# A change to a kernel

A Trainium2 kernel in raw Bass. Each change is traced through the code before it is run; then its result is given, and at the end why.

## The inputs

From the reference program:

~~~python
D_MODEL = 1024
BATCH = 1
SEQ = 256
DEPTH = 2
DEC_BATCH = 1
DEC_SEQ = 64
PAST_LEN = 256
CHUNK = 64
Q_BLOCK = 128
EPS = 1e-6
NEG_INF = -1e30
H_A = 4
DK_A = 32
DV_A = 64
GLA_RANK = 16
GLA_TAU = 16.0
H_D = 4
DK_D = 64
DV_D = 128
H_R = 4
DK_R = 64
DV_R = 64
ROPE_BASE = 10000.0
D_FF = 2816
W_GLA = H_A * DV_A
W_DIFF = H_D * DV_D
W_RET = H_R * DV_R
D_MIX = W_GLA + W_DIFF + W_RET
IN_SPLITS = (GLA_RANK, H_A * DK_A, H_A * DK_A, W_GLA, W_GLA,
             2 * H_D * DK_D, 2 * H_D * DK_D, W_DIFF,
             H_R * DK_R, H_R * DK_R, W_RET, W_RET)
D_IN = 3344
kernel_name = 'hymba_gla_diff_retention_macaron_step'
_drawn_inputs = setup_inputs
def setup_inputs(seed: int = 0) -> dict:
    key = jax.random.key(seed)
    ks = jax.random.split(key, 24)
    f32 = jnp.float32
    def nrm(k, shape, scale):
        return jax.random.normal(k, shape, f32) * scale
    def gain(k, shape):
        return 1.0 + 0.05 * jax.random.normal(k, shape, f32)
    return {
        'x_prompt': nrm(ks[0], (BATCH, SEQ, D_MODEL), 1.0),
        'x_sample': nrm(ks[1], (DEC_BATCH, DEC_SEQ, D_MODEL), 1.0),
        'cache_diff_k': nrm(ks[2], (DEPTH, DEC_BATCH, PAST_LEN, H_D, 2 * DK_D), 1.0),
        'cache_diff_v': nrm(ks[3], (DEPTH, DEC_BATCH, PAST_LEN, H_D, DV_D), 1.0),
        'state_gla': nrm(ks[4], (DEPTH, DEC_BATCH, H_A, DK_A, DV_A), 1.0),
        'state_ret': nrm(ks[5], (DEPTH, DEC_BATCH, H_R, DK_R, DV_R), 1.0),
        'ffn1_norm_pre': gain(ks[6], (DEPTH, D_MODEL)),
        'ffn1_w_up': nrm(ks[7], (DEPTH, D_MODEL, 2 * D_FF), D_MODEL ** -0.5),
        'ffn1_w_down': nrm(ks[8], (DEPTH, D_FF, D_MODEL), D_FF ** -0.5),
        'ffn1_norm_post': gain(ks[9], (DEPTH, D_MODEL)),
        'mix_norm_pre': gain(ks[10], (DEPTH, D_MODEL)),
        'w_in': nrm(ks[11], (DEPTH, D_MODEL, D_IN), D_MODEL ** -0.5),
        'w_gla_a2': nrm(ks[12], (DEPTH, GLA_RANK, H_A * DK_A), GLA_RANK ** -0.5),
        'b_gla_a': nrm(ks[13], (DEPTH, H_A * DK_A), 0.1),
        'gla_norm': gain(ks[14], (DEPTH, H_A, DV_A)),
        'diff_lambda': nrm(ks[15], (DEPTH, 4, DK_D), 0.1),
        'diff_subln': gain(ks[16], (DEPTH, DV_D)),
        'ret_norm': gain(ks[17], (DEPTH, H_R, DV_R)),
        'w_out': nrm(ks[18], (DEPTH, D_MIX, D_MODEL), D_MIX ** -0.5),
        'mix_norm_post': gain(ks[19], (DEPTH, D_MODEL)),
        'ffn2_norm_pre': gain(ks[20], (DEPTH, D_MODEL)),
        'ffn2_w_up': nrm(ks[21], (DEPTH, D_MODEL, 2 * D_FF), D_MODEL ** -0.5),
        'ffn2_w_down': nrm(ks[22], (DEPTH, D_FF, D_MODEL), D_FF ** -0.5),
        'ffn2_norm_post': gain(ks[23], (DEPTH, D_MODEL)),
    }
def setup_inputs(seed=0):
    import zlib
    import numpy as np
    out = dict(_drawn_inputs(seed))
    spreads = {}
    factors = {'diff_lambda': 3.473}
    for name, (base, spread) in spreads.items():
        noise = np.random.default_rng([zlib.crc32(name.encode()), seed]).standard_normal(out[name].shape)
        drawn = base * np.exp(spread * noise) if base else spread * noise
        out[name] = jnp.asarray(drawn.astype(out[name].dtype))
    for name, factor in factors.items():
        out[name] = (out[name] * factor).astype(out[name].dtype)
    return out
~~~

## The kernel

This version passes the check below. Parts that the changes do not touch are left out, as marked.

~~~python
from contextlib import ExitStack
import numpy as np
import concourse.bass as bass
from concourse import mybir
F32 = mybir.dt.float32
F32R = mybir.dt.float32r
U8 = mybir.dt.uint8
ACT = mybir.ActivationFunctionType
ALU = mybir.AluOpType
AX = mybir.AxisListType
P = 128
DEPTH, D, D_FF, D_IN = 2, 1024, 2816, 3344
T_P, T_S, PAST = 256, 64, 256
T = T_P + T_S
KD = D // P
KF = D_FF // P
TOK = (0, 128, 192)
EPS = 1e-6
RANK, H, DK_A, DV_A, DK_D, DV_D, DK_R, DV_R = 16, 4, 32, 64, 64, 128, 64, 64
# ... lines 20 to 25 left out
N_UP, N_DOWN, N_MIX, N_OUT = 2 * KF, 3 * KD, 27, KD
U_F1, U_MIX = 0, N_UP + N_DOWN
U_OUT = U_MIX + N_MIX
U_F2 = U_OUT + N_OUT
UNITS = U_F2 + N_UP + N_DOWN
SLOTS = 6
X_IN_BANK = (4, 5, 7)
X_BANK, Y_BANK = (0, 1, 4, 5, 7, 6), (0, 1, 4, 5, 7, 2)
G_F1, G_MIX = 0, KF + KD
G_OUT = G_MIX + N_MIX
G_F2 = G_OUT + N_OUT
GROUPS = G_F2 + KF + KD
GQ, GK, GV, RQ, RK, RV, GR, RG = 0, 1, 2, 4, 6, 8, 22, 24
# ... lines 39 to 41 left out
W_IN_TILE = (0, 1, 2, 3, 18, 19, 20, 21, 22, 23, 6, 10, 14, 7, 11, 15, 8, 12, 16, 9, 13, 17, 4, 5, 24, 25)
# ... lines 43 to 46 left out
LEVELS = (128, 64, 32, 16, 8, 4, 2, 1, 0)
SPLITS = DKK + DV + (GV, GV + 1, RV, RV + 1)
ATT = [(h, b) for h in range(H) for b in range(3)]
KEYS = (1, 2, 3)
# ... lines 51 to 88 left out
def milestones():
    pe, act, dve, pool = [], [], [], []
    for kind, *arg in SCHEDULE:
# ... lines 92 to 95 left out
        elif kind in ("tok", "ret_kt"):
# ... lines 97 to 117 left out
            dve += ["q_start", "k_end"]
        elif kind == "ketok":
            pe.append("ketok")
            act.append("ketok")
# ... lines 122 to 128 stand in the diff
            pe.append(f"ret_mu{n}")
            dve.append(f"ret_xc{n}")
        elif kind == "ret_dec":
            dve.append("ret_dec")
# ... lines 133 to 136 left out
        elif kind == "att_a":
            dve.append(f"att_a{n}")
        elif kind == "att_t":
            pe.append(f"att_t{n}")
            act.append(f"att_t{n}")
        elif kind == "att_o":
# ... lines 143 to 148 stand in the diff
            pe.append(f"ms_{n}")
        elif kind == "root":
            act.append(f"sqrt_{n}")
            dve.append(f"inv_{n}")
        elif kind == "gates":
            act.append("gates")
        elif kind == "spread":
            pe.append(f"spread{n}")
# ... lines 157 to 167 stand in the diff
        at[name] = (sum(x.shape[1] for x in parts), a.shape[1])
        parts.append(a.astype(np.float32))
    r = np.arange(P)
    add("ident", np.eye(P))
    add("ones", np.ones((P, 1)))
    add("eps", np.full((P, 1), EPS))
    lam = 0.8 - 0.6 * np.exp(-0.3 * np.arange(DEPTH))
# ... lines 175 to 191 stand in the diff
    for j in range(2):
        add(f"k_dec{j}", np.exp((last - loc)[None, :] * lg[2 * j + r // 64][:, None]))
    for j in range(2):
        add(f"q_dec{j}", np.exp((np.arange(T_S) + 1.0)[None, :] * lg[2 * j + r // 64][:, None]))
# ... lines 196 to 205 left out
    mean, pick = np.zeros((P, 8, 44)), np.zeros((P, 8, P))
    for q, (c, w) in ROW_AT.items():
        for h in range(w):
            rows = slice(h * P // w, (h + 1) * P // w)
            for g in (0, 32):
# ... lines 211 to 217 stand in the diff
        t = 64 * half[:, None] + np.arange(64)[None, :]
        s = r[:, None]
        m = (s // (2 * c) == t // (2 * c)) & (s % (2 * c) < c) & (t % (2 * c) >= c) if c else s == t
        m = np.concatenate([m, m & (half[:, None] == 1), m], axis=1)
        masks.append(m.reshape(P, -1, 2, c)[:, :, 1, :].reshape(P, -1) if c else m)
    return np.concatenate(parts, axis=1), at, np.concatenate(masks, axis=1).astype(np.uint8)
def build(nc, ins, outs, table_at):
    ctx = ExitStack()
    with ctx:
        def sb(name, shape, dt=F32):
            return ctx.enter_context(nc.sbuf_tensor(name, shape, dt))
        def sem(name):
            return ctx.enter_context(nc.semaphore(name))
        raw0 = (nc.sbuf_base + 31) // 32 * 32
        raw = [sb(f"raw{s}", [P, KD * P]) for s in range(SLOTS)]
        w_h = [sb(f"w_h{s}", [P, KD * P], F32R) for s in range(SLOTS)]
        w_l = [nc.alloc_sbuf_tensor_at(f"w_l{s}", [P, KD * P], F32R, offset=raw0 + s * 4 * KD * P) for s in range(SLOTS)]
# ... lines 235 to 241 stand in the diff
        pick = sb("pick", [P, 8, P], F32R)
        mask = sb("mask", [P, (6 + 2) * 96], U8)
        par = sb("par", [P, DEPTH, PARAMS])
        a2 = sb("a2", [P, DEPTH, P])
# ... lines 246 to 265 left out
        xn_h = place("xn_h", [P, KD, T], F32R)
        xn_l = place("xn_l", [P, KD, T], F32R)
# ... lines 268 to 295 left out
        probs_t = place("probs_t", [P, 3, P])
# ... lines 297 to 319 left out
        ps = ctx.enter_context(nc.psum_tensor("ps", [P, 8, 512], F32))
# ... lines 321 to 325 left out
        def slot(l, u):
            return (l * UNITS + u) % SLOTS
        def C(name):
            a, n = table_at[name]
            return const[:, a:a + n]
# ... lines 331 to 335 left out
        par_loaded, lam_loaded = sem("parameters_loaded"), sem("lambda_and_a2_loaded")
        tables_loaded = sem("tables_loaded")
        pick_loaded = sem("pick_loaded")
# ... lines 339 to 344 stand in the diff
        evac = sem("evac")
        x_new = sem("x_new")
        y_norm = sem("y_norm")
# ... lines 348 to 373 left out
        def mark(who, instruction, name):
            reached[who] = reached[who] % len(MILESTONES[who]) + 1
            assert place_of[who][name] == reached[who], (who, name, MILESTONES[who][reached[who] - 1])
            instruction.then_inc(mix[who], 1)
        def after(e, l, who, name):
            e.wait_ge(mix[who], l * len(MILESTONES[who]) + place_of[who][name])
        def then_pass(e):
# ... lines 381 to 386 stand in the diff
                sp.wait_ge(w_used, l * UNITS + u + 1)
                sp.dma_start(raw[s][:, 0:k * P].rearrange("p (k c) -> p k c", k=k), src).then_inc(raw_in[s], 16)
            def columns(w, l, c, r0=0, r1=D):
                return w[l, r0:r1, c].rearrange("(k p) c -> p k c", p=P)
            def up_pair(l, u0, w_up, q, i):
# ... lines 392 to 404 left out
            for k in range(KD):
# ... lines 406 to 410 left out
                sp.dma_start(raw[k // 2][:, k % 2 * 512:k % 2 * 512 + 512].rearrange("p (g c) -> p g c", g=2), rows[:, :, 0:2 * P]
                             ).then_inc(raw_in[k // 2] if k % 2 else raw_first[k // 2], 16)
            up_pair(0, U_F1, ins["ffn1_w_up"], 2, 0)
            sp.dma_start(const[:, P:FIRST], ins["tables"][:, P:FIRST]).then_inc(first_consts, 16)
            norms = ("ffn1_norm_post", "mix_norm_pre", "mix_norm_post", "ffn2_norm_pre", "ffn2_norm_post")
            for n, name in enumerate(norms):
                r = (n + 1) * DEPTH * KD
                sp.dma_start(par_in[r:r + DEPTH * KD, :], ins[name].rearrange("l (k p) -> (l k) p", p=P)).then_inc(par_loaded, 16)
            sp.dma_start(par_in[ROW_B:ROW_B + DEPTH, :], ins["b_gla_a"]).then_inc(par_loaded, 16)
            sp.dma_start(par_in[ROW_GLA:ROW_GLA + 2 * DEPTH, :], ins["gla_norm"].rearrange("l (j h) v -> (l j) (h v)", j=2)
                         ).then_inc(par_loaded, 16)
            sp.dma_start(par_in[ROW_ATT:ROW_ATT + DEPTH, :], ins["diff_subln"]).then_inc(par_loaded, 16)
            sp.dma_start(par_in[ROW_RET:ROW_RET + 2 * DEPTH, :], ins["ret_norm"].rearrange("l (j h) v -> (l j) (h v)", j=2)
# ... lines 424 to 437 stand in the diff
            for hf in range(2):
                r, c = half(0, hf)
                sp.wait_ge(y_rows, 2 * hf + 1)
                sp.dma_start(outs["y_prompt"][0, r * P:(r + 1) * P, c], x_out[:, r, c]).then_inc(y_stored, 16)
            for hf in range(2):
                r, c = half(2, hf)
                sp.wait_ge(y_last, hf + 1)
                sp.dma_start(outs["y_sample"][0, :, c], x_out[64:128, r, c]).then_inc(y_stored, 16)
# ... lines 446 to 452 left out
        def hi(act, l, u, i=0):
            if u >= UNITS:
                l, u = l + 1, u - UNITS
# ... lines 456 to 469 stand in the diff
                for k in range(1, KD):
                    pool.wait_ge(y_norm, (l * 3 + m) * KD + k + 1)
                    pool.tensor_tensor(x[:, k, :], x[:, k, :], y[:, k, :], ALU.add).then_inc(x_new, 1)
# ... lines 473 to 479 left out
            def dist(l, n):
                c = LEVELS[n]
                cols = slice(0, T_P if c >= 64 else T)
# ... lines 483 to 489 left out
            def qk(l, n):
                cols = slice(0, T_P if LEVELS[n] >= 64 else T)
# ... lines 492 to 497 left out
            pool.memset(a2[:, :, :], 0.0).then_inc(zeroed, 1)
            pool.memset(pick[:, :, :].bitcast(F32), 0.0).then_inc(zeroed, 1)
            for l in range(DEPTH):
                sum_x(l, 0)
                if l == 0:
                    for i in range(PIECES):
                        pool.wait_ge(w_used, SLOTS + 8 + 5 * i)
                        a, b = FIRST + i * (NCONST - FIRST) // PIECES, FIRST + (i + 1) * (NCONST - FIRST) // PIECES
                        pool.dma_start(const[:, a:b], ins["tables"][:, a:b]).then_inc(tables_loaded, 16)
                    pool.wait_ge(zeroed, 2)
                    pool.dma_start(pick[0:44, :, :].rearrange("p a b -> p (a b)"), ins["tables"][0:44, NCONST:]).then_inc(pick_loaded, 16)
                    pool.wait_ge(w_used, SLOTS + 8 + 5 * PIECES)
                    pool.dma_start(mask[:, :], ins["masks"]).then_inc(masks_loaded, 16)
                pool.wait_ge(w_used, SLOTS + l * UNITS + U_MIX)
# ... lines 512 to 524 left out
                for hh in range(2):
                    pool.dma_start(s0_r[64 * hh:64 * hh + 64, :, 64 * hh:64 * hh + 64],
                                   ins["state_ret"][l, 0].rearrange("(j h) d v -> h d j v", j=2)[hh]).then_inc(states_in, 16)
# ... lines 528 to 572 left out
            for hf in range(2):
                r, c = half(2, hf)
                pool.wait_ge(y_scaled, hf + 1)
                pool.tensor_tensor(x_out[:, r, c], x_out[:, r, c], x_in[:, r, c], ALU.add).then_inc(y_last, 1)
# ... lines 577 to 579 left out
        def _(pe):
            pe.sem_inc(w_used, SLOTS)
            def product(out, s, blk, xh, xl, first, last):
                w = slice(blk * P, blk * P + P)
# ... lines 584 to 589 stand in the diff
                    mm = product(ps[:, bank, 0:T], s, k, xh[:, k, :], xl[:, k, :], i == 0, i == KD - 1)
                if k1 == KD:
                    mm.then_inc(w_used, 1)
            def opening_step(l, u0, n, i, order=range(KD), xh=xn_h, xl=xn_l):
                pe.wait_ge(xn_lo, (l * 4 + n) * KD + i + 1)
# ... lines 595 to 601 stand in the diff
                for t in range(OPENING):
                    if t == OPENING - 1:
                        stat_x(l, m)
# ... lines 605 to 611 stand in the diff
            def stat_y(l, m):
                pe.wait_ge(y_acc, (l * 3 + m + 1) * (KD - 1) + 2)
                for i in range(3):
                    pe.matmul(ps_stat[:, i:i + 1], ssum[:, TOK[i]:TOK[i] + P], C("ones")[:, 0:1], start=i == 0, stop=False,
                              skip_group_check=True)
                pe.wait_ge(y_sq, (l * 3 + m + 1) * KD)
                for i in range(3):
                    mm = pe.matmul(ps_stat[:, i:i + 1], sq[1][:, TOK[i]:TOK[i] + P], C("ones")[:, 0:1], start=False, stop=True,
                                   skip_group_check=True)
# ... lines 621 to 630 left out
            def ffn(l, u0, g0, norm, n, m):
                def up_pair(i, q, free):
                    pe.wait_ge(w_lo, 6 * i + (l * UNITS + u0 + 2 * q + 2))
                    if free:
                        pe.wait_ge(evac, 3 * i + (l * GROUPS + g0 + q - 2))
# ... lines 636 to 646 left out
                def down_pair(i):
                    for b in range(2):
                        pe.wait_ge(evac, 2 * i + (l * GROUPS + g0 + KF + b - 1))
                        for t, (a, z_) in enumerate(THIRD):
                            u = u0 + N_UP + 3 * b + t
                            pe.wait_ge(w_lo, 6 * i + (l * UNITS + u + 1))
# ... lines 653 to 655 left out
                            mm.then_inc(w_used, 1)
# ... lines 657 to 659 left out
                if last:
                    pe.wait_ge(evac, l * GROUPS + g0 + KF)
# ... lines 662 to 664 left out
                if last:
                    pe.wait_ge(evac, l * GROUPS + g0 + KF + KD - 1)
                    pe.wait_ge(x_turned, 6)
                    turned(y, Y_BANK, 0, KD - 1, y_turn)
                    pe.wait_ge(evac, l * GROUPS + g0 + KF + KD)
# ... lines 670 to 691 left out
            def first_step(k):
                s = k // 2
                pe.wait_ge(w_hi if k % 2 else first_hi, s + 1)
# ... lines 695 to 697 left out
                pe.wait_ge(w_lo if k % 2 else first_lo, s + 1)
# ... lines 699 to 701 left out
                for t in range(OPENING):
                    mm = pe.matmul(ps[:, t, 0:T], w_h[s][:, first_block(t, k)], xn_l[:, k, :], start=False, stop=k == KD - 1)
                    if k == KD - 1:
                        mm.then_inc(w_used, 1)
            def first_opening():
# ... lines 707 to 713 left out
                pe.transpose(ps_m[:, 2, 0:2 * KD], par_in[0:2 * KD, :], C("ident")[0:2 * KD, 0:2 * KD]).then_inc(par_mm, 1)
# ... lines 715 to 723 left out
                pe.transpose(ps_m[:, 3, 0:ROWS], par_in[0:ROWS, :], C("ident")[0:ROWS, 0:ROWS]).then_inc(par_mm, 1)
# ... lines 725 to 737 left out
            def shared_free(l, kind, n=""):
                i = SHARED.index((kind, n))
                if i:
                    who, name = READER[SHARED[i - 1][0]]
                    after(pe, l, who, f"{name}{SHARED[i - 1][1]}")
                else:
                    pe.wait_ge(evac, l * GROUPS + G_MIX + OPENING)
            def mixer_step(l, kind, n):
                bank3 = ps[:, 3, :]
                if kind == "past":
                    pe.wait_ge(past_in, (l + 1) * 32)
                    pe.wait_ge(evac, l * GROUPS + G_MIX + OPENING + n + 1)
                    for h in range(H):
                        mm = pe.transpose(ps_m[:, n, h * P:(h + 1) * P], kc_raw[:, n, h * P:(h + 1) * P], C("ident"))
                    mark("pe", mm, f"kct{n}")
# ... lines 753 to 759 stand in the diff
                    shared_free(l, kind, n)
                    for i in range(3):
                        mm = pe.transpose(bank3[:, i * P:(i + 1) * P], z[:, PLACE[SPLITS[n]], TOK[i]:TOK[i] + P], C("ident"))
                    mark("pe", mm, f"tok{n}")
                elif kind == "level":
                    if n < 8:
                        after(pe, l, "pool", f"qk{n}")
                    if n:
# ... lines 768 to 774 stand in the diff
                        todo = [(0, 3, 0)]
                    elif n == 1:
                        todo = [(1, 0, 0), (0, 2, 0)]
# ... lines 778 to 794 left out
                elif kind == "gla_state":
# ... lines 796 to 799 left out
                    mark("pe", pe.matmul(ps[:, 4, 256:512], gk_tok[:, 2, :], gv_tok[:, 2, :], start=True, stop=True,
                                         skip_group_check=True), "gla_state")
                elif kind == "gla_o":
# ... lines 803 to 816 stand in the diff
                    shared_free(l, kind, n)
                    q, k = z[:, RQ + n, :], z[:, RK + n, :]
                    for at, w, si, ti, st in ((256, 256, 0, 0, True), (0, 128, P, P, False), (128, 128, TOK[2], TOK[2], False)):
                        for hh, bank in ((0, 3), (1, 7)):
                            r = half_rows(hh)
                            mm = pe.matmul(ps[:, bank, at:at + w], k[r, si:si + P], q[r, ti:ti + w], start=st, stop=at == 128,
                                           skip_group_check=True)
# ... lines 824 to 830 left out
                elif kind == "ret_state":
# ... lines 832 to 834 left out
                    for j in range(2):
                        c = slice(j * P, (j + 1) * P)
                        for i in range(2):
                            pe.matmul(bank3[:, 2 * j * P:(2 * j + 1) * P], rk_tok[:, i, c], rv_tok[:, i, c], start=i == 0, stop=i == 1,
                                      skip_group_check=True)
# ... lines 840 to 850 left out
                elif kind == "att_s":
                    h, b = ATT[n]
                    keys = KEYS[b] * P
                    pe.wait_ge(evac, l * GROUPS + G_MIX + DKK[h] + 2)
# ... lines 855 to 859 left out
                    else:
                        both = qz[:, h % 2, T_P:T + T_S]
                        pe.matmul(ps[:, 4, 0:PAST], both, kc_t[:, h, :], start=True, stop=True, skip_group_check=True)
                        mm = pe.matmul(ps[:, 4, PAST:keys], both, k[:, TOK[2]:T], start=True, stop=True, skip_group_check=True)
                    mark("pe", mm, f"att_s{n}")
                elif kind == "att_t":
                    after(pe, l, "dve", f"att_a{n}")
# ... lines 867 to 887 stand in the diff
                    if n == "a":
                        shared_free(l, kind, n)
                    elif n == "b":
# ... lines 891 to 898 left out
                    else:
                        for i in range(3):
                            mm = pe.matmul(ps[:, STAT_BANK[n], T + i:T + i + 1], z[:, STAT_OF[n], TOK[i]:TOK[i] + P], C("head128"), start=True, stop=True,
                                           skip_group_check=True)
                    mark("pe", mm, f"ms_{n}")
                elif kind == "spread":
# ... lines 905 to 907 left out
                    bank = 4 + j % 2
# ... lines 909 to 915 left out
                elif kind == "out":
                    if n == 0:
                        pe.wait_ge(evac, l * GROUPS + G_MIX + N_MIX)
                        after(pe, l, "act", "tok7")
                    opening_step(l, U_OUT, 2, n, HEAD_ORDER, xw_h, xw_l)
            for l in range(DEPTH):
# ... lines 922 to 925 left out
                for kind, *arg in SCHEDULE:
                    if kind == "part":
                        v, k0, k1 = arg
                        if k0 == 0:
                            pe.wait_ge(w_lo, l * UNITS + U_MIX + v + 1)
                            if G_PRIOR[v] is not None:
                                pe.wait_ge(evac, l * GROUPS + G_MIX + G_PRIOR[v] + 1)
# ... lines 933 to 935 left out
                for v in range(OPENING, N_OUT):
                    pe.wait_ge(w_lo, l * UNITS + U_OUT + v + 1)
                    if v >= 6:
                        pe.wait_ge(evac, l * GROUPS + G_OUT + v - 5)
# ... lines 940 to 945 left out
        def _(act):
            act.dma_start(const[:, 0:P], ins["tables"][:, 0:P]).then_inc(ident_loaded, 16)
            act.dma_start(par_in[0:DEPTH * KD, :], ins["ffn1_norm_pre"].rearrange("l (k p) -> (l k) p", p=P)).then_inc(gain_loaded, 16)
            for c in range(KD // 2):
                cols = slice(2 * c * P, 2 * (c + 1) * P)
                act.dma_start(x_in[64:128, 2, cols], ins["x_sample"][0, :, cols]).then_inc(x_chunk[c], 16)
# ... lines 952 to 954 left out
            def split_hi(l, n, k, src, gain):
                scale = 1.0 if gain is None else gains[l][:, gain, k:k + 1]
                dst = xw_h if gain is None else xn_h
                act.activation(dst[:, k, :], src[:, k, :], ACT.Copy, scale=scale).then_inc(xn_hi, 1)
# ... lines 959 to 991 left out
            def ffn(l, u0, norm, n):
# ... lines 993 to 1030 left out
                if last:
                    for hf in range(2):
                        act.wait_ge(x_turn, hf + 1)
                        for i in range(3):
                            r, c = half(i, hf)
                            act.activation(x_out[:, r, c], ps[:, X_BANK[2 * i + hf], :], ACT.Copy).then_inc(x_turned, 1)
# ... lines 1037 to 1044 left out
            def mixer_step(l, kind, n):
# ... lines 1046 to 1056 left out
                elif kind == "logit":
                    after(act, l, "pe", "logit")
                    mark("act", act.activation(wgt[0][:, :], ps[:, 7, 0:T], ACT.Abs, bias=smalls[l][:, C_BIAS:C_BIAS + 1]), "abs")
                    act.drain()
                    act.activation(wgt[0][:, :], wgt[0][:, :], ACT.Exp, scale=-1.0)
                    act.drain()
# ... lines 1063 to 1078 left out
                elif kind == "gla_keys":
# ... lines 1080 to 1083 left out
                    act.drain()
# ... lines 1085 to 1095 left out
                elif kind == "att_s":
                    b, s = ATT[n][1], n % 2
                    keys = KEYS[b] * P
# ... lines 1099 to 1102 left out
                                           accum_out=tiny[:, 12 + 2 * s + m:13 + 2 * s + m])
                    mark("act", i, f"att_e{n}")
                elif kind == "att_t":
                    keys = KEYS[ATT[n][1]]
# ... lines 1107 to 1114 stand in the diff
                        after(act, l, "pe", f"att_o{n}")
# ... lines 1116 to 1121 stand in the diff
                        act.activation(z[:, 6:8, :], y[:, 6:8, :], ACT.Square)
                        i = act.activation(z[:, 2:4, :], y[:, 2:4, :], ACT.Square)
                    else:
                        i = act.activation(z[:, STAT_OF[n], :], y[:, STAT_OF[n], :], ACT.Square)
# ... lines 1126 to 1130 left out
                elif kind == "gates":
                    act.wait_ge(evac, l * GROUPS + G_MIX + N_MIX)
# ... lines 1133 to 1167 left out
            for hf in range(2):
                r, c = half(2, hf)
                act.wait_ge(y_turn, hf + 1)
                act.activation(x_in[:, r, c], ps[:, Y_BANK[4 + hf], :], ACT.Copy, scale=inv[:, 2:3]).then_inc(y_scaled, 1)
# ... lines 1172 to 1177 left out
        def _(dve):
# ... lines 1179 to 1184 left out
            def first_half_lo(k):
                s, c = k // 2, slice(k % 2 * 512, k % 2 * 512 + 512)
                dve.wait_ge(w_hi if k % 2 else first_hi, s + 1)
                dve.tensor_tensor(w_l[s][:, c], raw[s][:, c], w_h[s][:, c], ALU.subtract).then_inc(w_lo if k % 2 else first_lo, 1)
            def other_params():
# ... lines 1190 to 1192 left out
                                rows[:, 2 * KD:ROW_B].rearrange("p (n l k) -> p n l k", n=5, l=DEPTH))
                for at, r, w in ((C_BIAS, ROW_B, 1), (C_GLA, ROW_GLA, 2), (C_ATT, ROW_ATT, 1), (C_RET, ROW_RET, 2)):
                    i = dve.tensor_copy(par[:, :, 6 * KD + at:6 * KD + at + w],
                                        rows[:, r:r + DEPTH * w].rearrange("p (l w) -> p l w", w=w))
# ... lines 1197 to 1203 stand in the diff
                for l in range(DEPTH):
                    dve.tensor_scalar(smalls[l][:, C_ATT1:C_ATT1 + 1], smalls[l][:, C_ATT:C_ATT + 1],
                                      C("lam")[:, DEPTH + l:DEPTH + l + 1], None, ALU.mult)
                dve.drain()
                dve.tensor_reduce(lam_e[:, :], lam_p[:, :, :], axis=AX.X, op=ALU.add).then_inc(lam_s, 1)
            def lambda_final():
# ... lines 1210 to 1213 left out
                dve.drain()
                for l in range(DEPTH):
                    dve.tensor_tensor(smalls[l][:, C_LAM:C_LAM + 1], smalls[l][:, C_LAM:C_LAM + 1], C("lam")[:, l:l + 1], ALU.add)
                dve.drain()
# ... lines 1218 to 1220 left out
                dve.drain()
# ... lines 1222 to 1235 left out
            def add_first(k):
                dve.tensor_tensor(y[:, k, :], y[:, k, :], ps_rs[:, 0:T], ALU.mult).then_inc(y_norm, 1)
            def post(l, n, norm):
                add_first(0)
                dve.drain()
                dve.tensor_tensor(x[:, 0, :], x[:, 0, :], y[:, 0, :], ALU.add).then_inc(x_new, 1)
# ... lines 1242 to 1247 left out
            def sum_x(l, m):
                dve.wait_ge(sq_x, (l * 3 + m) * KD + 4)
                dve.scalar_tensor_tensor(ssum[:, :], y[:, 0, :], D * EPS / P, y[:, 1, :], ALU.add, ALU.add)
                dve.drain()
                dve.tensor_tensor(ssum[:, :], ssum[:, :], y[:, 2, :], ALU.add)
                dve.drain()
                dve.tensor_tensor(ssum[:, :], ssum[:, :], y[:, 3, :], ALU.add)
                dve.drain()
                dve.wait_ge(x_sum_hi, l * 3 + m + 1)
                dve.tensor_tensor(ssum[:, :], ssum[:, :], ssum_x[:, :], ALU.add).then_inc(x_sum, 1)
            def root_x(l, m):
                dve.wait_ge(x_root, l * 3 + m + 1)
                dve.reciprocal(rs[:, :], sq[0][:, :])
                dve.drain()
# ... lines 1262 to 1350 left out
            def mixer_step(l, kind, n):
# ... lines 1352 to 1366 left out
                elif kind == "level":
# ... lines 1368 to 1372 left out
                    elif n == 1:
                        dve.drain()
# ... lines 1375 to 1378 left out
                    else:
                        dve.drain()
# ... lines 1381 to 1409 left out
                elif kind == "att_s":
                    h, b = ATT[n]
                    keys, s = KEYS[b] * P, n % 2
# ... lines 1413 to 1421 left out
                    dve.drain()
                    mark("dve", dve.tensor_reduce(tiny[:, 8 + 2 * s:8 + 2 * s + maps], pr, axis=AX.X, op=ALU.max, negate=True),
                         f"att_max{n}")
                elif kind == "att_a":
                    b, s = ATT[n][1], n % 2
                    keys = KEYS[b] * P
# ... lines 1428 to 1432 left out
                    dve.drain()
                    if b < 2:
                        p1 = probs[:, s, keys:2 * keys]
                        dve.tensor_scalar(p1, p1, inv_p[:, 1:2], smalls[l][:, C_LAM:C_LAM + 1], ALU.mult, ALU.mult)
                        dve.drain()
                        i = dve.scalar_tensor_tensor(p0, p0, inv_p[:, 0:1], p1, ALU.mult, ALU.subtract)
# ... lines 1439 to 1449 stand in the diff
                elif kind == "ret_dec":
                    dve.drain()
                    for j in range(2):
                        dve.tensor_tensor(q_r[:, j, :], z[:, RQ + j, T_P:T], C(f"q_dec{j}"), ALU.mult)
# ... lines 1454 to 1476 left out
                elif kind == "ret_mu":
                    dve.drain()
                    after(dve, l, "pe", f"ret_mu{n}")
                    mark("dve", dve.tensor_tensor(y[:, 6 + n, :], y[:, 6 + n, :], bank3[:, 0:T], ALU.subtract), f"ret_xc{n}")
                elif kind == "root":
                    after(dve, l, "act", f"sqrt_{n}")
                    if n == "a":
                        dve.reciprocal(inv_a, root_a)
                        dve.drain()
                        dve.memset(inv_2[:, :].bitcast(F32), 0.0)
                        dve.drain()
                        dve.tensor_copy(inv_2[0:44, :], inv_a)
                        dve.drain()
# ... lines 1490 to 1493 left out
                elif kind == "spread":
# ... lines 1495 to 1500 left out
                    if n in (0, 1, 6, 7):
                        dve.drain()
# ... lines 1503 to 1510 left out
            for l in range(DEPTH):
# ... lines 1512 to 1544 left out
                for kind, *arg in SCHEDULE:
                    if kind == "part":
                        v, k0, k1 = arg
# ... lines 1548 to 1577 left out
def kernel(**inputs):
# ... lines 1579 to 1583 left out
    tables, table_at, masks = constants()
    arrays, ins, outs = {}, {}, {}
    for name in _INS + ["tables", "masks"]:
        a = _np.ascontiguousarray(tables if name == "tables" else masks if name == "masks" else inputs[name])
        arrays[f"in_{name}_dram"] = a
        ins[name] = nc.dram_tensor(f"in_{name}_dram", a.shape, _mybir.dt.from_np(a.dtype), kind="ExternalInput").ap()
    for name, shape in _OUTS.items():
        outs[name] = nc.dram_tensor(f"out_{name}_dram", shape, F32, kind="ExternalOutput").ap()
# ... lines 1592 to 1594 left out
~~~

## The check

Each version is built for the chip and then run in the instruction-level simulator with its race detector on. The run must end, and the outputs must be finite and agree with the reference within bounds. A version can fail by a data race, a semaphore race, a deadlock, NaN or inf, wrong values, a read of memory that it has not written, or a refusal by the build. The simulator fills memory that was never written with NaN and refuses most reads of bytes that still belong to an earlier tile.

## Change 1, to the kernel above

~~~diff
--- before.py
+++ after.py
@@ -122,7 +122,9 @@
         elif kind in ("gla_state", "ret_state"):
             pe.append(kind)
             dve.append(kind)
-        elif kind in ("gla_o", "rot", "ret_s", "ret_o"):
+        elif kind == "rot":
+            dve.append(f"rot{n}")
+        elif kind in ("gla_o", "ret_s", "ret_o"):
             pe.append(f"{kind}{n}")
             dve.append(f"{kind}{n}")
         elif kind == "ret_mu":
@@ -143,6 +145,7 @@
             pe.append(f"att_o{n}")
             if n % 3 == 2:
                 act.append(f"att_o{n}")
+                dve.append(f"att_o{n}")
         elif kind == "squares":
             act.append(f"squares_{n}")
         elif kind == "stat":
@@ -157,11 +160,10 @@
             dve.append(f"head{n}")
     return {"pe": pe, "act": act, "dve": dve, "pool": pool}
 MILESTONES = milestones()
-READER = {"tok": ("act", "tok"), "rot": ("dve", "rot"), "ret_kt": ("act", "ret_kt"), "ketok": ("act", "ketok"), "ret_s": ("dve", "ret_s"),
+READER = {"tok": ("act", "tok"), "ret_kt": ("act", "ret_kt"), "ketok": ("act", "ketok"), "ret_s": ("dve", "ret_s"),
           "ret_state": ("dve", "ret_state"), "ret_o": ("dve", "ret_o"), "ret_mu": ("dve", "ret_xc"), "stat": ("act", "sqrt_")}
 SHARED = [(kind, "" if not arg else arg[0]) for kind, *arg in SCHEDULE
-          if kind in READER and (kind, *arg) not in (("rot", 0), ("rot", 1), ("stat", "b"), ("stat", "c"))]
-ROT_BANK = (6, 7, 3, 3)
+          if kind in READER and (kind, *arg) not in (("stat", "b"), ("stat", "c"))]
 def constants():
     parts, at = [], {}
     def add(name, a):
@@ -175,17 +177,11 @@
     add("lam", np.tile(np.concatenate([lam, 1.0 - lam])[None, :], (P, 1)))
     add("mean64", np.kron(np.eye(2), np.ones((64, 64))) / 64.0)
     add("head128", np.ones((P, 1)) / 128.0)
-    rot = np.zeros((P, P))
-    for g in (0, 64):
-        for i in range(32):
-            rot[g + 32 + i, g + i] = -1.0
-            rot[g + i, g + 32 + i] = 1.0
-    add("rot", rot)
     pos = np.concatenate([np.arange(T_P), PAST + np.arange(T_S)]).astype(np.float32)
     inv = np.float32(10000.0) ** (-np.arange(32, dtype=np.float32) / np.float32(32))
     ang = pos[None, :] * inv[r % 32][:, None]
     add("cos", np.cos(ang.astype(np.float32)))
-    add("sin", np.sin(ang.astype(np.float32)))
+    add("sin", np.sin(ang.astype(np.float32)) * np.where(r % 64 < 32, -1.0, 1.0)[:, None])
     lg = np.log(1.0 - 2.0 ** (-5.0 - np.arange(H)))
     loc = np.concatenate([np.arange(T_P), np.arange(T_S)])
     last = np.concatenate([np.full(T_P, T_P - 1), np.full(T_S, T_S - 1)])
@@ -211,7 +207,6 @@
                 mean[rows, q, g + c + h] = w / P
                 pick[g + c + h, q, rows] = 1.0
     add("mean", mean.reshape(P, -1))
-    add("fold", r[:, None] % T_S == np.arange(T_S)[None, :])
     add("pick", pick.reshape(P, -1))
     masks, half = [], r // 64
     for c in LEVELS[2:]:
@@ -235,7 +230,7 @@
         x = sb("x", [P, KD, T])
         y = sb("y", [P, KD, T])
         NCONST = sum(n for _, n in table_at.values())
-        FIRST = table_at["rot"][0]
+        FIRST = table_at["cos"][0]
         N_PAR = 16 * 9
         NCONST -= 8 * P
         const = sb("const", [P, NCONST])
@@ -339,6 +334,7 @@
         zeroed = sem("a2_and_pick_zeroed")
         states_in = sem("states_in")
         masks_loaded = sem("masks_loaded")
+        turned_halves = [sem(f"rotary_halves_exchanged{n}") for n in range(4)]
         par_mm = sem("par_mm")
         raw_in = [sem(f"raw_in{s}") for s in range(SLOTS)]
         w_hi, w_lo, w_used = sem("w_hi"), sem("w_lo"), sem("w_used")
@@ -381,6 +377,8 @@
             e.sem_inc(passed, 1)
         block = ctx.enter_context(nc.Block())
         rearr = lambda t: t[:, :, :].rearrange("p a b -> p (a b)")
+        def low_rank(t, c):
+            return t[:, :].rearrange("p (k c) -> p k c", c=P)[:, :, c:c + RANK]
         @block.sync
         def _(sp):
             def load(l, u, s, src, k):
@@ -424,14 +422,23 @@
                          ).then_inc(par_loaded, 16)
             sp.wait_ge(zeroed, 1)
             sp.dma_start(a2[0:RANK, :, :], ins["w_gla_a2"].rearrange("l r c -> r l c")).then_inc(lam_loaded, 16)
+            sp.dma_start(a2[32:32 + RANK, :, :], ins["w_gla_a2"].rearrange("l r c -> r l c")).then_inc(lam_loaded, 16)
             sp.dma_start(lam_in[:, :, :, :].rearrange("p l a b -> p (l a b)"),
                          ins["diff_lambda"].rearrange("(o l) a b -> o (l a b)", o=1).broadcast_to([P, DEPTH * 4 * DK_D])
                          ).then_inc(lam_loaded, 16)
             for l in range(DEPTH):
                 ffn(l, U_F1, ins["ffn1_w_up"], ins["ffn1_w_down"], 1 if l == 0 else 0)
-                for v in range(N_MIX):
-                    c = 0 if v == 0 else RANK + W_IN_TILE[v - 1] * P
+                sp.wait_ge(w_used, l * UNITS + U_MIX + 1)
+                sp.dma_start(low_rank(raw[slot(l, U_MIX)], 0), columns(ins["w_in"], l, slice(0, RANK))
+                             ).then_inc(raw_in[slot(l, U_MIX)], 16)
+                for v in range(1, N_MIX):
+                    c = RANK + W_IN_TILE[v - 1] * P
                     load(l, U_MIX + v, slot(l, U_MIX + v), columns(ins["w_in"], l, slice(c, c + P)), KD)
+                    n = v - RQ - 7
+                    if 0 <= n < 4:
+                        sp.wait_ge(evac, l * GROUPS + G_MIX + RQ + n + 2)
+                        for g in range(0, P, 32):
+                            sp.dma_start(y[g:g + 32, n, :], z[g ^ 32:(g ^ 32) + 32, RQ + n, :]).then_inc(turned_halves[n], 16)
                 for v in range(N_OUT):
                     load(l, U_OUT + v, slot(l, U_OUT + v), columns(ins["w_out"], l, slice(v * P, v * P + P)), KD)
                 ffn(l, U_F2, ins["ffn2_w_up"], ins["ffn2_w_down"])
@@ -456,14 +463,20 @@
             if l < DEPTH:
                 s, cols = slot(l, u), blocks_of(u) * P
                 act.wait_ge(raw_in[s], 16 * i + landed(l, u))
-                act.activation(w_h[s][:, 0:cols], raw[s][:, 0:cols], ACT.Copy).then_inc(w_hi, 1)
+                if u == U_MIX:
+                    act.activation(low_rank(w_h[s], 0), low_rank(raw[s], 0), ACT.Copy).then_inc(w_hi, 1)
+                else:
+                    act.activation(w_h[s][:, 0:cols], raw[s][:, 0:cols], ACT.Copy).then_inc(w_hi, 1)
         def lo(dve, l, u, i=0):
             if u >= UNITS:
                 l, u = l + 1, u - UNITS
             if l < DEPTH:
                 s, cols = slot(l, u), blocks_of(u) * P
                 dve.wait_ge(w_hi, 6 * i + (l * UNITS + u + 1))
-                dve.tensor_tensor(w_l[s][:, 0:cols], raw[s][:, 0:cols], w_h[s][:, 0:cols], ALU.subtract).then_inc(w_lo, 1)
+                if u == U_MIX:
+                    dve.tensor_tensor(low_rank(w_h[s], 32), low_rank(raw[s], 0), low_rank(w_h[s], 0), ALU.subtract).then_inc(w_lo, 1)
+                else:
+                    dve.tensor_tensor(w_l[s][:, 0:cols], raw[s][:, 0:cols], w_h[s][:, 0:cols], ALU.subtract).then_inc(w_lo, 1)
         @block.gpsimd
         def _(pool):
             def add_y(l, m):
@@ -584,6 +597,13 @@
                 pe.matmul(out, w_h[s][:, w], xl, start=first, stop=False)
                 pe.matmul(out, w_l[s][:, w], xh, start=False, stop=False)
                 return pe.matmul(out, w_h[s][:, w], xh, start=False, stop=last)
+            def low_rank_part(s, bank, k0, k1):
+                for k in range(k0, k1):
+                    w = w_h[s][:, k * P:(k + 1) * P]
+                    pe.matmul(ps[:, bank, 0:T], w, xn_l[:, k, :], start=k == 0, stop=False)
+                    mm = pe.matmul(ps[:, bank, 0:T], w, xn_h[:, k, :], start=False, stop=k == KD - 1)
+                if k1 == KD:
+                    mm.then_inc(w_used, 1)
             def tile_part(s, bank, k0, k1, order=range(KD), xh=xn_h, xl=xn_l):
                 for i in range(k0, k1):
                     k = order[i]
@@ -595,7 +615,10 @@
                 for t in range(OPENING):
                     if i == 0:
                         pe.wait_ge(w_lo, l * UNITS + u0 + t + 1)
-                    tile_part(slot(l, u0 + t), t, i, i + 1, order, xh, xl)
+                    if u0 + t == U_MIX:
+                        low_rank_part(slot(l, u0 + t), t, i, i + 1)
+                    else:
+                        tile_part(slot(l, u0 + t), t, i, i + 1, order, xh, xl)
             def opening(l, u0, n, m):
                 for i in range(KD // 2):
                     opening_step(l, u0, n, i)
@@ -605,7 +628,10 @@
                     for i in range(KD // 2, KD):
                         if t == 0:
                             pe.wait_ge(xn_lo, (l * 4 + n) * KD + i + 1)
-                        tile_part(slot(l, u0 + t), t, i, i + 1)
+                        if u0 + t == U_MIX:
+                            low_rank_part(slot(l, u0 + t), t, i, i + 1)
+                        else:
+                            tile_part(slot(l, u0 + t), t, i, i + 1)
             def stat_x(l, m):
                 pe.wait_ge(x_sum, l * 3 + m + 1)
                 pe.matmul(ps_stat[:, 0:T], C("ones").broadcast_to([P, P]), ssum[:, :], start=True, stop=True).then_inc(x_stat, 1)
@@ -753,7 +779,7 @@
                 elif kind == "logit":
                     pe.wait_ge(evac, l * GROUPS + G_MIX + 1)
                     if l == 0:
-                        pe.wait_ge(lam_loaded, 32)
+                        pe.wait_ge(lam_loaded, 48)
                     mark("pe", pe.matmul(ps[:, 7, 0:T], a2[:, l, :], alr[:, :], start=True, stop=True), "logit")
                 elif kind == "tok":
                     pe.wait_ge(evac, l * GROUPS + G_MIX + SPLITS[n] + 2)
@@ -768,7 +794,6 @@
                         after(pe, l, "dve", f"score{n - 1}")
                     else:
                         after(pe, l, "act", "kct1")
-                        after(pe, l, "dve", "rot1")
                     qs, ks = (z[:, GQ, :], z[:, GK, :]) if n == 8 else (qk_w[n % 2][:, 0, :], qk_w[n % 2][:, 1, :])
                     todo = [(tile, at, b) for at, tile in ((0, 1), (1, 2), (2, 0)) for b in range(2) if n == 2 or (at, b) != (1, 0)]
                     if n == 0:
@@ -803,14 +828,6 @@
                     after(pe, l, "act", "placed")
                     pe.wait_ge(states_in, (l + 1) * 96)
                     mark("pe", heads_out(5 + n, n, scores, gv_tok, s0_a, q_s[:, :]), f"gla_o{n}")
-                elif kind == "rot":
-                    pe.wait_ge(evac, l * GROUPS + G_MIX + RQ + n + 2)
-                    if n >= 2:
-                        shared_free(l, kind, n)
-                    else:
-                        after(pe, l, "act", "abs")
-                        after(pe, l, "dve", "minus")
-                    mark("pe", pe.matmul(ps[:, ROT_BANK[n], 0:T], C("rot"), z[:, RQ + n, :], start=True, stop=True), f"rot{n}")
                 elif kind == "ret_s":
                     after(pe, l, "dve", "rot3")
                     after(pe, l, "dve", f"ret_s{n - 1}" if n else "score8")
@@ -867,21 +884,17 @@
                     after(pe, l, *(("act", f"att_t{n - 1}") if n else ("dve", "gla_o1")))
                     for kt in range(KEYS[ATT[n][1]]):
                         p = probs[:, n % 2, kt * P:(kt + 1) * P]
-                        if ATT[n][1] < 2:
-                            mm = pe.transpose(ps[:, 6, kt * P:(kt + 1) * P], p, C("ident"))
-                        else:
-                            mm = pe.matmul(ps[:, 6, kt * P:kt * P + T_S], p, C("fold"), start=True, stop=True)
+                        mm = pe.transpose(ps[:, 6, kt * P:(kt + 1) * P], p, C("ident"))
                     mark("pe", mm, f"att_t{n}")
                 elif kind == "att_o":
                     h, b = ATT[n]
                     after(pe, l, "act", f"att_t{n}")
                     if b == 0:
                         after(pe, l, "act", f"tok{4 + h}")
-                        after(pe, l, *(("act", f"att_o{n - 1}") if h else ("dve", "ret_s1")))
+                        after(pe, l, "dve", f"att_o{n - 1}" if h else "ret_s1")
                     for kt in range(KEYS[b]):
                         v = vc[:, kt, h * P:(h + 1) * P] if b == 2 and kt < 2 else dv_tok[:, kt, h, :]
-                        o, w = (slice(b * P, (b + 1) * P), P) if b < 2 else (slice(T_P, T), T_S)
-                        mm = pe.matmul(ps[:, 7, o], v, probs_t[:, kt, 0:w], start=b == 0, stop=kt == b, skip_group_check=True)
+                        mm = pe.matmul(ps[:, 7, b * P:(b + 1) * P], v, probs_t[:, kt, :], start=b == 0, stop=kt == b, skip_group_check=True)
                     mark("pe", mm, f"att_o{n}")
                 elif kind == "stat":
                     after(pe, l, "act", f"squares_{n}")
@@ -1107,8 +1120,7 @@
                     after(act, l, "pe", f"att_t{n}")
                     if n:
                         after(act, l, "pe", f"att_o{n - 1}")
-                    w = P if ATT[n][1] < 2 else T_S
-                    mark("act", act.activation(probs_t[:, 0:keys, 0:w], ps[:, 6, 0:keys * P].rearrange("p (k c) -> p k c", c=P)[:, :, 0:w],
+                    mark("act", act.activation(probs_t[:, 0:keys, :], ps[:, 6, 0:keys * P].rearrange("p (k c) -> p k c", c=P),
                                                ACT.Copy), f"att_t{n}")
                 elif kind == "att_o":
                     if n % 3 == 2:
@@ -1116,6 +1128,7 @@
                         mark("act", act.activation(y[:, 2 + n // 3, :], ps[:, 7, 0:T], ACT.Copy), f"att_o{n}")
                 elif kind == "squares":
                     act.drain()
+                    after(act, l, "dve", {"a": "att_o5", "b": "att_o8", "c": "att_o11"}[n])
                     if n == "a":
                         after(act, l, "dve", "ret_xc1")
                         act.activation(z[:, 0:2, :], y[:, 0:2, :], ACT.Square)
@@ -1197,7 +1210,7 @@
                 i.then_inc(params, 1)
                 dve.drain()
             def lambda_sums():
-                dve.wait_ge(lam_loaded, 32)
+                dve.wait_ge(lam_loaded, 48)
                 dve.wait_ge(first_consts, 16)
                 lam_v = lam_in[:, :, :, :].rearrange("p l (a b) d -> p (l a) b d", b=2)
                 dve.tensor_tensor(lam_p[:, :, :], lam_v[:, :, 0, :], lam_v[:, :, 1, :], ALU.mult)
@@ -1439,11 +1452,15 @@
                     else:
                         i = dve.tensor_scalar(p0, p0, inv_p[:, 0:1], smalls[l][:, C_MAPS:C_MAPS + 1], ALU.mult, ALU.mult)
                     mark("dve", i, f"att_a{n}")
+                elif kind == "att_o":
+                    if n % 3 == 2:
+                        after(dve, l, "act", f"att_o{n}")
+                        v = y[:, 2 + n // 3, T_P:T]
+                        mark("dve", dve.tensor_tensor(v, v, ps[:, 7, T:T + T_S], ALU.add), f"att_o{n}")
                 elif kind == "rot":
-                    zt, t = z[:, RQ + n, :], y[:, 7, :]
-                    after(dve, l, "pe", f"rot{n}")
-                    dve.drain()
-                    dve.tensor_tensor(t, ps[:, ROT_BANK[n], 0:T], C("sin"), ALU.mult)
+                    zt, t = z[:, RQ + n, :], y[:, n, :]
+                    dve.wait_ge(turned_halves[n], (l + 1) * 64)
+                    dve.tensor_tensor(t, t, C("sin"), ALU.mult)
                     dve.tensor_tensor(zt, zt, C("cos"), ALU.mult)
                     dve.drain()
                     mark("dve", dve.tensor_tensor(zt, zt, t, ALU.add), f"rot{n}")
~~~

### Trace

1. The hunks in order.
- `milestones`: `rot` leaves the PE list. DVE gains `att_o{n}` for n % 3 == 2.
- `READER`, `SHARED`, `ROT_BANK`: bank 3 loses its rot users.
- Tables: "rot" and "fold" go, `sin` takes a sign, and `FIRST` starts at "cos".
- Four `turned_halves` semaphores and `low_rank` appear.
- SP: a second a2 DMA, a 16-column load for U_MIX, and 16 exchange DMAs per layer from z[4..7] to y[0..3].
- `hi`/`lo`: U_MIX puts high parts in columns 0:16 of each w_h block and low parts in 32:48.
- PE: `low_rank_part`, logit wait of 48, no rot, no fold, att_o 128 wide in bank 7.
- ACT: full `probs_t` copy, and squares waits for DVE.
- DVE: `lam_loaded` 48, an att_o add, and rot on y[:, n].

2. Low-rank value. `low_rank` views 1024 columns as 8 blocks of 128 and takes [c, c+16). Output row m of the product is column m of w_h, so rows 0..15 hold hi·(xl+xh) and rows 32..47 hold lo·(xl+xh). With a2 at rows 0:16 and 32:48, the logit sums both. The old three-term product lacked only lo·xl, so the value is right.

3. What about the other 96 columns of w_h? U_MIX = 44+24 = 68, slot 2 for l=0. Earlier up units filled all 1024 columns of slot 2, so the stale columns are old finite weights. Their products land in alr rows 16..31 and 48..127, where a2 is zero from `pool.memset(a2[:, :, :], 0.0)`. A finite number times zero is zero. For l=1, the slot is (135+68) % 6 = 5 if UNITS = 68+27+8+68... added up: U_OUT = 95, U_F2 = 103, UNITS = 171, so the slot is 239 % 6 = 5, also filled long before.

4. Ordering of that slot. The SP load waits `w_used` ≥ U_MIX+1. With the initial `sem_inc(w_used, SLOTS)`, that means 63 units are used, so unit 62, the previous owner, is finished. ACT waits for raw, DVE waits `w_hi`, and PE waits `w_lo`. The DVE write to w_h 32:48 is disjoint from ACT's 0:16 and precedes every PE read. DVE reads raw before `w_lo`, and raw is reloaded only after `w_used`. `low_rank_part` increments `w_used` once at k1 == 8; steps with k1 < 8 do not. start is set at k == 0 only and stop on the last product. The count matches.

5. a2: the new DMA follows `sp.wait_ge(zeroed, 1)`; the a2 memset is the first increment. Three DMAs give 48, and both waiters ask for the full 48, so no partial completion can satisfy them.

6. Exchange index. n = v-11, so v = 11..14. z tile 4+n is group 5+n, evacuated at count 6+n; `RQ + n + 2` gives exactly that. Could SP's wait stall the evacuation? When v=11 is loaded, unit 5 is already used by PE (11+1-6 = 6 units). SP waits for evacuation 6, which is group 5, whose matmuls are done. It could hang if an evacuating engine first needed unit 12, whose load waits for unit 6. The evacuation lines are left out, but units up to 11 are already issued, six ahead. Last, v=14 waits for group 8 with unit 14 issued: the same distance.

7. Rotation value. For g=0, y[0:32] gets z[32:64]; for g=32, z[0:32]; 64 and 96 likewise. The old matrix gave -z[g+32+i] on the low half and +z[g+i] on the high half. The sign moved into sin, -1 for r % 64 < 32. Equal. Both tensors are SBUF, in separate DMA partition ranges through dim 0.

8. Rotation semaphore. Four DMAs of 16 give 64 per n and layer, and DVE waits (l+1)·64: 64, then 128. Each n has its own semaphore and layer 1 is issued after layer 0 is consumed. The in-place write of `zt` comes after the DMA's read of z completed, by the same wait. The two multiplies write different tiles; a drain precedes the add. The removed leading drain guarded t, which was the one tile `y[:, 7, :]` for every n; the evacuation of zt precedes the DMA that was waited for.

9. Is y[0..3] free from the DMA's issue to rot n? Earlier y users are `sum_x` (squares) and `y_norm` adds. DVE's `x_sum` feeds `stat_x`, which PE waits for inside the opening, before group 5. `x_new` precedes the split of xn. Later, gla_o output goes to y[0..1]; levels come before it, and level 0 formerly waited for rot1. Thus rot0 and rot1 precede gla_o on DVE. y[2] is first written by att_o2; PE's att_o0 waits for DVE ret_s1, and ret_s0 waits for rot3. Any scratch use of y in the omitted GLA steps cannot be seen.

10. Waits that left with rot: "abs" and "minus" guarded bank 7. Level 0 still waits `qk0` from the pool, which rests on the decay computed from the logit through abs. The wait for rot1 protected a PSUM read that no longer exists. In `shared_free`, the successor of rot3 now waits for the reader before it. Could ret_kt have needed rot3 that way? Its PE lines are left out; ret_s keeps its explicit `after(pe, l, "dve", "rot3")`.

11. Table arrival. cos and sin come in the late pieces under `tables_loaded`, now also the first ones of that region. The DVE waiter is in omitted lines. Old DVE could have inherited PE's wait through rot, so this is an open risk. "pick" is still the last table, so `NCONST -= 8 * P` still matches.

12. att_o, b == 2. Probabilities have 128 rows: 64 tokens times two maps. Transposed, columns 0:64 and 64:128 give ps[:, 7, 256:320] and 320:384. ACT copies 0:320 and DVE adds 320:384, since T=320 and T_S=64. The fold is replaced exactly; `C_MAPS` already scales each half. start is true only at b == 0, which clears the bank's bits; by the Trainium skill's PSUM page the clear columns 256:384 are overwritten at kt=0 and accumulate at kt=1, 2.

13. Bank 7 order. ACT read, then DVE read after `after(dve, l, "act", f"att_o{n}")`, so the two never collide. The next head's PE write (n=3) waits for DVE att_o2, which follows ACT. Squares wait: a→5 (y[2], y[3]), b→8, c→11. DVE does att_o before that step in the same SCHEDULE order, so no cycle is visible.

14. Do stats sit in the new columns? `ps[:, STAT_BANK[n], T + i]` is columns 320..322, and `STAT_BANK` is left out. If b were in bank 7, att_o11 would overwrite it unless sqrt_b came first. In that bank, though, ACT's read already had to be ordered against PE's att_o writes. ms_c follows DVE's att_o11. This stays open only by the unseen schedule.

15. Weighing. Values, counts and slots agree everywhere printed. Remaining risks are lost transitive orders: tables to DVE, ret_kt after rot3, and stat b. The riskiest new access is the exchange DMA into y[:, n] with z rewritten in place, closed by `dve.wait_ge(turned_halves[n], (l + 1) * 64)`. The forecast is a pass; a data race would be the next candidate.

Verdict before the run: it passes the check (chance of passing: 77 in 100).

### Result

The version passed the check.

## Why change 1 passed

A near version failed with a data race:

~~~text
PsumBankConflict: PSUM bank conflict (core 0): Activation READ(ps) and the earlier DVE READ(ps) both use PSUM bank 7, partitions 0-31, and nothing orders them: the earlier instruction is DVE instruction #360 and engine Activation is only synchronized with DVE instructions through #355.
Prior Instruction I-9272 : DVE TensorCopy wait:S[mix_pe]>=42 out=[dt.float32@y_set+896:[[2560, 128], [1, 64]]] in=[dt.float32@ps_set+3840:[[4096, 128], [1, 64]]] 
Current Instruction I-7419 : ACT Activation wait:S[mix_pe]>=42 out=[dt.float32@y_set+640:[[2560, 128], [1, 256]]] in=[dt.float32@ps_set+3584:[[4096, 128], [1, 256]], 0, 1, 0] func=ActivationFunctionType.Copy  update:S[mix_act]++1
~~~

From that version to this one:

~~~diff
--- before.py
+++ after.py
@@ -892,6 +892,4 @@
                     if b == 0:
                         after(pe, l, "act", f"tok{4 + h}")
-                        if h:
-                            after(pe, l, "act", f"att_o{n - 1}")
                         after(pe, l, "dve", f"att_o{n - 1}" if h else "ret_s1")
                     for kt in range(KEYS[b]):
@@ -1128,5 +1126,5 @@
                     if n % 3 == 2:
                         after(act, l, "pe", f"att_o{n}")
-                        mark("act", act.activation(y[:, 2 + n // 3, 0:T_P], ps[:, 7, 0:T_P], ACT.Copy), f"att_o{n}")
+                        mark("act", act.activation(y[:, 2 + n // 3, :], ps[:, 7, 0:T], ACT.Copy), f"att_o{n}")
                 elif kind == "squares":
                     act.drain()
@@ -1457,8 +1455,6 @@
                 elif kind == "att_o":
                     if n % 3 == 2:
-                        after(dve, l, "pe", f"att_o{n}")
+                        after(dve, l, "act", f"att_o{n}")
                         v = y[:, 2 + n // 3, T_P:T]
-                        dve.tensor_copy(v, ps[:, 7, T_P:T])
-                        dve.drain()
                         mark("dve", dve.tensor_tensor(v, v, ps[:, 7, T:T + T_S], ALU.add), f"att_o{n}")
                 elif kind == "rot":
~~~

The easiest place to break is PSUM bank 7 after `att_o` for n % 3 == 2. The fold matmul is gone, so PE leaves the sample result in two halves, `ps[:, 7, 256:320]` and `ps[:, 7, 320:384]`, and now two engines read that bank: ACT copies columns 0:320 and DVE adds 320:384.

The near version let both start on the same PE milestone. In its message, DVE I-9272 reads from `ps_set+3840` (bank 7, column 256) and ACT I-7419 reads from `ps_set+3584` (bank 7, column 0). Both wait only for `S[mix_pe]>=42`. The columns are disjoint and both accesses are reads, but the message reports a conflict because they share the bank and nothing orders them. The PSUM page states the same rule for a bank and quadrant, reads against reads included.

Here `after(dve, l, "act", f"att_o{n}")` holds the DVE read until the ACT copy has completed. ACT now writes all of `y[:, 2 + n // 3, :]`, so this wait also orders the in-place add on `v`.

The next head's PE write needs only `after(pe, l, "dve", f"att_o{n - 1}" if h else "ret_s1")`, since DVE's milestone follows ACT's. Squares waits for `att_o5`, `att_o8` and `att_o11` on DVE before reading `y`.

On a chip. No chip run of this version is shown, and a pass in the simulator leaves that open.

The trace in hindsight. The forecast was right. Step 13 decided it: it named both readers of bank 7, the ACT-to-DVE wait and the PE wait on DVE's mark. 

Step 15 ranked the exchange DMA as the riskiest access, while the near run broke at bank 7, which step 13 had closed.

Steps 9, 10, 11 and 14 leaned on left-out lines: other uses of `y`, what "minus" and `ret_kt` order, the DVE wait for the tables, and `STAT_BANK`. The pass shows that none of these fails the check, without showing which line orders each. It also settles step 6: the SP wait on `evac` does not hang in the simulator.

To carry over. When a change makes a second engine read a PSUM bank that another engine already reads, check that one read waits for the other, even at disjoint columns, and that the next PE write waits for the later of the two.
